# A change to a kernel

A Trainium2 kernel in raw Bass. Each change is traced through the code before it is run; then its result is given, and at the end why.

## The inputs

From the reference program:

~~~python
D_MODEL = 1024
BATCH = 1
SEQ = 512
DEPTH = 2
D_FF = 2816
MLSTM_HEADS = 4
MLSTM_HEAD_DIM = 64
MLSTM_WIDTH = MLSTM_HEADS * MLSTM_HEAD_DIM
MLSTM_CHUNK = 64
SSM_HEADS = 8
SSM_HEAD_DIM = 64
SSM_WIDTH = SSM_HEADS * SSM_HEAD_DIM
SSM_STATE = 128
SSM_GROUPS = 2
SSM_CONV = 4
SSM_CONV_DIM = SSM_WIDTH + 2 * SSM_GROUPS * SSM_STATE
SSM_CHUNK = 128
DIFF_HEADS = 4
DIFF_QK_DIM = 32
DIFF_V_DIM = 64
DIFF_WIDTH = DIFF_HEADS * DIFF_V_DIM
Q_BLOCK = 128
REL_BUCKETS = 32
REL_MAX_DIST = 128
D_MIX = MLSTM_WIDTH + SSM_WIDTH + DIFF_WIDTH
IN_SPLIT_SIZES = (MLSTM_WIDTH, MLSTM_WIDTH, MLSTM_WIDTH, MLSTM_WIDTH, MLSTM_HEADS, MLSTM_HEADS,
                  SSM_WIDTH, SSM_CONV_DIM, SSM_HEADS,
                  2 * DIFF_HEADS * DIFF_QK_DIM, 2 * DIFF_HEADS * DIFF_QK_DIM, DIFF_WIDTH)
D_IN = sum(IN_SPLIT_SIZES)
NORM_EPS = 1e-6
DEPTH_2 = 1
GRID_W = 64
CTX_LEN = 256
MIX_WIDTH = D_MODEL
DN_WIDTH = MIX_WIDTH // 2
DN_HEADS = 4
DN_HEAD_DIM = DN_WIDTH // DN_HEADS
def setup_inputs(seed=0):
    out = dict(first_inputs(seed))
    for name, value in second_inputs(seed + 1).items():
        if name != "x":
            out[name + "_2"] = value
    return out
def setup_inputs(seed=0):
    import zlib
    import numpy as np
    out = dict(_drawn_inputs(seed))
    spreads = {}
    factors = {'ssm_conv_b': 5.277,
     'ctx_2': 6.973,
     'c_ctx_2': 8.0,
     'b_mod_2': 8.0,
     'norm1_2': 8.0,
     'norm2_2': 8.0,
     'a_log_2': 3.73,
     'dn_norm_2': 8.0,
     'pool_scale_2': 4.297,
     'norm_f_2': 2.827}
    for name, (base, spread) in spreads.items():
        noise = np.random.default_rng([zlib.crc32(name.encode()), seed]).standard_normal(out[name].shape)
        drawn = base * np.exp(spread * noise) if base else spread * noise
        out[name] = __import__('jax').numpy.asarray(drawn.astype(out[name].dtype))
    for name, factor in factors.items():
        out[name] = (out[name] * factor).astype(out[name].dtype)
    return out
~~~

## The kernel

This version passes the check below. Parts that the changes do not touch are left out, as marked.

~~~python
import numpy as np
import concourse.bass as bass
import concourse.mybir as mybir
from concourse.alu_op_type import AluOpType as ALU
F32 = mybir.dt.float32
FR = mybir.dt.float32r
U32 = mybir.dt.uint32
ACT = mybir.ActivationFunctionType
AX = mybir.AxisListType.X
T = 512
D = 1024
FF = 2816
# ... lines 13 to 17 left out
SLOT = 2048
CONSTS = ["ident", "one", "b32", "GT", "LE", "LT", "GE", "NEGU", "bd"]
def const_arrays():
# ... lines 21 to 33 left out
    nf = np.maximum(n, 1).astype(np.float32)
# ... lines 35 to 59 left out
    out, at = {}, 0
# ... lines 61 to 67 left out
    def tick(self, key, by=1):
        self.n += by
        assert self.value.setdefault(key, self.n) == self.n, key
        return self.sem, by
    def at(self, key):
        return self.sem, (self.value.get(key, 1) if self.k.counting else self.value[key])
# ... lines 74 to 76 left out
    def tick(self, key, by=1):
        return self.count.tick((self.name, key), by)
    def at(self, key):
        return self.count.at((self.name, key))
# ... lines 81 to 83 left out
    def wait_ge(self, *points):
        for sem, v in points:
            if self.seen.get(sem.name, 0) < v:
                self.seen[sem.name] = v
                self.h.wait_ge(sem, v)
# ... lines 89 to 91 left out
class Ring:
    def __init__(self, k, name, slots, before=None):
        self.slots, self.count, self.released = slots, 0, {}
        self.landed = [k.count(f"{name}{i}") for i in range(len(slots))]
        self.before = before or {}
    def reserve(self, m):
        self.count += m
        return self.count - m
    def load(self, e, n, src, w=SLOT):
# ... lines 101 to 108 left out
    def at(self, n):
        return self.landed[n % len(self.slots)].at(n)
    def slot(self, n, w=SLOT):
# ... lines 112 to 114 left out
def mm3(e, out, l, r, start, stop):
    mm(e, out, l[0], r[0], start, False)
    mm(e, out, l[0], r[1], False, False)
    return mm(e, out, l[1], r[0], False, stop)
def tt(e, out, a, b, op):
    return e.h.tensor_tensor(out, a, b, op)
# ... lines 121 to 124 left out
def stt(e, out, a, s, b, op0, op1):
    return e.h.scalar_tensor_tensor(out, a, s, b, op0, op1)
def act(e, out, a, f, bias=0.0, scale=1.0, acc=None):
    if acc is not None:
        return e.h.activation(out, a, f, bias=bias, scale=scale, accum_out=acc)
    return e.h.activation(out, a, f, bias=bias, scale=scale)
def v3(ap, a):
    return ap.rearrange("p (a b) -> p a b", a=a)
def v4(ap, a, b):
    return ap.rearrange("p (a b c) -> p a b c", a=a, b=b)
class Space:
    def __init__(self, *regions):
        self.regions, self.used = regions, [0] * len(regions)
    def get(self, n):
        n = (n + 7) // 8 * 8
        for i, r in enumerate(self.regions):
            if self.used[i] + n <= r.shape[1]:
                self.used[i] += n
                return r[:, self.used[i] - n:self.used[i]]
        raise MemoryError(n)
# ... lines 145 to 151 stand in the diff
        al = self.al
        self.ring = Ring(self, "w_landed", [al(SLOT) for _ in range(NSLOT)])
        self.kst = al(128 * len(CONSTS))
        self.K = {n: self.kst[:, i * 128:(i + 1) * 128] for i, n in enumerate(CONSTS)}
        self.CO = {n: i * 128 for i, n in enumerate(CONSTS)}
# ... lines 157 to 161 left out
        self.xT = v3(al(4096), 8)
        self.hTf = al(4096)
        self.hT = v3(self.hTf, 8)
        self.rstd = al(512)
# ... lines 166 to 170 left out
        self.two = [al(512), al(512)]
# ... lines 172 to 185 left out
    def at(self, a, n, dt=F32):
        h = self.nc.alloc_sbuf_tensor_at(f"b{self.nbuf}", [128, n], dt, offset=MEM_AT + 4 * a)
        self.nbuf += 1
        self.where[h.name] = a
        return h[:, :]
    def al(self, n):
        a = self.top
        self.top += (n + 7) // 8 * 8
        assert self.top <= self.NM, (self.top, self.NM)
        return self.at(a, n)
    def reset(self, to=None):
        self.top = self.base if to is None else to
    def fr(self, ap):
        return self.at(self.where[ap.tensor.name] + ap.offset, ap.shape[1], FR)
    def parts(self, hi, lo, n=512):
        h, l = v3(self.fr(hi), 8), v3(self.fr(lo), 8)
        return lambda k: (h[:, k, 0:n], l[:, k, 0:n])
    def col(self, n, i=0, w=1):
        return self.cols[:, self.coff[n][0] + i:self.coff[n][0] + i + w]
# ... lines 205 to 209 left out
class Stage:
    def __init__(self, k, kind, name):
        self.k, self.name = k, name
        self.P, self.S, self.V, self.G = (Part(k.count(f"{kind}_{n}"), name) for n in ("sums", "acts", "vecs", "pools"))
        self.ends = []
    def enter(self, e):
        for c, key in self.before.ends:
            e.wait_ge(c.at(key))
# ... lines 218 to 221 left out
class Item:
# ... lines 223 to 228 stand in the diff
        self.ulo = [fr(region[:, 2048 * i + 1024:2048 * i + 2048]) for i in range(3)]
    def add(self, kind, src, w, tag, nf=8):
# ... lines 231 to 250 stand in the diff
        it = self.items[i]
        return self.P.at(("sum", i + 1 if it.kind == "tok" and it.half == 0 else i))
# ... lines 253 to 260 stand in the diff
        e.wait_ge(self.S.at(("hi", i)))
        tt(e, lo, src, hi.bitcast(F32), ALU.subtract).then_inc(*self.V.tick(("lo", i)))
        if self.items[i].half:
            self.k.ring.released[self.items[i].n] = [(self.V, ("lo", i))]
    def fm_pe(self, e, i, bank, n, src, ready, order=range(8)):
        hi, lo, _ = self.views(i)
        e.wait_ge(self.V.at(("lo", i)))
        for k in order:
            e.wait_ge(ready(k))
            t = mm3(e, bank[:, 0:n], (hi[:, k, :], lo[:, k, :]), src(k), k == order[0], k == order[-1])
        t.then_inc(*self.P.tick(("sum", i)))
    def tok_pe(self, e, i, bank, src, ready):
        half = self.items[i].half
        w = [self.views(j) for j in (i - half, i - half + 1)]
        e.wait_ge(self.V.at(("lo", i - half + 1)))
        for t in (2 * half, 2 * half + 1):
            c = slice(t * 128, t * 128 + 128)
            for k in range(8):
                hi, lo, _ = w[k // 4]
# ... lines 280 to 283 left out
        p.then_inc(*self.P.tick(("sum", i)))
    def stat_act(self, e, k, src, there):
        n = src.shape[1]
        out = self.k.two[k % 2] if k else self.k.nacc
        e.wait_ge(there)
        if k > 2:
            e.wait_ge(self.V.at(("add", k - 2)))
        act(e, out[:, 0:n], src, ACT.Square).then_inc(*self.S.tick(("sq", k)))
    def stat_dve(self, e, k, src):
# ... lines 293 to 296 left out
        tt(e, acc, acc, self.k.two[k % 2][:, 0:src.shape[1]], ALU.add).then_inc(*self.V.tick(("add", k)))
    def norm_pe(self, e, bank, n, there):
        e.wait_ge(there)
        mm(e, bank[:, 0:n], self.k.K["one"], self.k.nacc[:, 0:n]).then_inc(*self.P.tick("norm"))
# ... lines 301 to 308 left out
    def scale_act(self, e, n, dst, full=None):
        r = self.k.rstd[:, 0:n]
        e.wait_ge(self.V.at("recip"))
        act(e, r, r, ACT.Sqrt).then_inc(*self.S.tick("rstd"))
        for k in range(8):
            e.wait_ge(self.V.at(("scaled", k)))
            e.h.copy(dst(k)[0], self.norm_tmp(k, n, full)).then_inc(*self.S.tick(("nhi", k)))
    def scale_dve(self, e, n, src, dst, scale_col, shift_col=None, full=None):
        r = self.k.rstd[:, 0:n]
        e.wait_ge(self.S.at("rstd"))
        for k in range(9):
            if k < 8:
                tmp = self.norm_tmp(k, n, full)
                if k > 1:
                    e.wait_ge(self.V.at(("h", k - 2)))
                t = stt(e, tmp, src[:, k, :], scale_col(k), r, ALU.mult, ALU.mult)
                if shift_col is not None:
                    t.then_inc(*self.V.tick(("unshifted", k)))
                    e.wait_ge(self.V.at(("unshifted", k)))
                    t = ts(e, tmp, tmp, shift_col(k), ALU.add)
                t.then_inc(*self.V.tick(("scaled", k)))
            if k:
                j = k - 1
                e.wait_ge(self.S.at(("nhi", j)))
                tt(e, dst(j)[1], self.norm_tmp(j, n, full), dst(j)[0].bitcast(F32), ALU.subtract).then_inc(
                    *self.V.tick(("h", j)))
    def small_pe(self, e, bank, w, n, src):
        hi, lo = (v3(x[:, 128 * w:128 * w + 128], 8) for x in (self.k.swh, self.k.swl))
# ... lines 337 to 351 left out
class Modulation(Stage):
# ... lines 353 to 365 left out
    def bank(self, j):
        return self.k.bank[1 + j % 7]
# ... lines 368 to 416 left out
    def act(self, e):
        k, A, nc = self.k, self.k.A, self.k.nc
        e.h.dma_start(k.cols, A["cols"]).then_inc(*self.dma["cols"].tick(0, 16))
        e.h.dma_start(k.kst, A["k_const"]).then_inc(*self.dma["k_const"].tick(0, 16))
        e.h.dma_start(k.sel[0:4, :], A["k_sel"]).then_inc(*self.dma["k_sel"].tick(0, 16))
        e.h.dma_start(k.rows, A["rows"]).then_inc(*self.dma["rows"].tick(0, 16))
        e.h.dma_start(self.smw, A["smallw"]).then_inc(*self.dma["smallw"].tick(0, 16))
        e.wait_ge(self.dma["cols"].at(0))
        act(e, self.tmp, k.col("c", 0, 16), ACT.Tanh, scale=0.5).then_inc(*self.S.tick("tanh"))
        self.consts(e)
        e.h.dma_start(self.xt0, A["x"].rearrange("(t p) d -> p t d", p=128)).then_inc(*self.dma["x"].tick(0, 16))
        e.h.copy(k.swh, self.smw).then_inc(*self.S.tick("swh"))
        self.evict(e, 1)
        yield
# ... lines 431 to 444 left out
        for dst, at, c, n in ((k.A1, 8, 0, "norm1"), (k.A2, 32, 0, "norm2"), (k.Ac, 8, 1, "norm1")):
# ... lines 446 to 453 left out
        self.raw, self.cn, self.ctmp, self.tile0, self.dst, self.scale = raw, n, tmp, tile0, dst, scale
# ... lines 455 to 477 left out
        act(e, y, x, ACT.Tanh, scale=0.5).then_inc(*self.S.tick(("ctanh", i)))
# ... lines 479 to 499 left out
class Delta(Stage):
    def __init__(self, k, name, nt, kT, Kt, Vt, qT, ab, O, inputs, al=None):
        super().__init__(k, "delta", name)
        al = al or k.al
        self.nt, self.kT, self.Kt, self.Vt, self.qT, self.ab, self.O, self.inputs = nt, kT, Kt, Vt, qT, ab, O, inputs
        w8 = lambda: v3(al(8 * nt), nt)
        self.a, self.beta, self.x, self.e_, self.u, self.d = (w8() for _ in range(6))
        self.nb, self.eg, self.bg, self.tail, self.etot = (w8() for _ in range(5))
# ... lines 508 to 527 left out
    def pe(self, e):
        k, P, S, V, G, K, J = self.k, self.P, self.S, self.V, self.G, self.k.K, self.J
        B, nt, n8 = k.bank, self.nt, 8 * self.nt
# ... lines 531 to 540 left out
        for s in range(nt):
# ... lines 542 to 565 left out
            for lev in range(6):
                for j in J:
# ... lines 568 to 571 left out
                    else:
                        hi = 256 if lev == 0 else 384
# ... lines 574 to 583 left out
            for j in J:
                lo, hi = self.half(j)
# ... lines 586 to 609 left out
    def act(self, e):
        k, P, S, V, G = self.k, self.P, self.S, self.V, self.G
        nt, n8, B = self.nt, 8 * self.nt, k.bank
# ... lines 613 to 616 left out
        act(e, self.e_, self.d, ACT.Exp, scale=-1.0).then_inc(*S.tick("exp"))
# ... lines 618 to 624 left out
        act(e, self.e_, self.e_, ACT.Exp, scale=-1.0).then_inc(*S.tick("bexp"))
# ... lines 626 to 632 left out
        for s in range(nt):
# ... lines 634 to 656 left out
            for j in self.J:
                lo = self.half(j)[0]
# ... lines 659 to 669 left out
    def dve(self, e):
        k, P, S, V, G, K = self.k, self.P, self.S, self.V, self.G, self.k.K
        nt, B = self.nt, k.bank
# ... lines 673 to 702 left out
        for s in range(nt):
# ... lines 704 to 745 left out
            for j in self.J:
                e.wait_ge(P.at((s, j, "state")))
                st = k.ctxS[:, j, :]
                stt(e, st, st, self.sc(self.etot, s, j), B[j][:, 0:128], ALU.mult, ALU.add).then_inc(
                    *V.tick((s, j, "state")))
                if self.qT is not None:
                    o = self.O[:, self.tile(s, j), (j % 4) * 128:(j % 4) * 128 + 128]
                    stt(e, o, B[j][:, 128:256], self.sc(self.eg, s, j), o, ALU.mult, ALU.add).then_inc(
# ... lines 754 to 758 left out
        k, S, V, G = self.k, self.S, self.V, self.G
# ... lines 760 to 773 left out
class Context(Conv):
    def __init__(self, k):
        super().__init__(k, "ctx", "ctx")
        al = k.al
# ... lines 778 to 784 left out
        self.hp = k.parts(k.hTf, k.low, 256)
# ... lines 786 to 788 left out
                       lambda i: self.kT[:, i, :] if i < 4 else self.vT[:, i - 4, :], lambda i: 1.0 if i < 4 else None)
# ... lines 790 to 795 stand in the diff
        for i in range(8):
            self.load_sp(e, i)
        yield
    def bank(self, i):
        return self.k.bank[2 + i % 4]
    def turn(self, m):
        t = m % 2
        src, dst = (self.kT, self.Kt) if m < 2 else (self.vT, self.Vt)
# ... lines 804 to 807 left out
        k, P, S, V = self.k, self.P, self.S, self.V
# ... lines 809 to 834 left out
    def act(self, e):
        k, P, S, V = self.k, self.P, self.S, self.V
        self.enter(e)
        e.h.dma_start(self.ct, k.A["ctx"].rearrange("(t p) d -> p t d", p=128)).then_inc(*self.dma.tick(0, 16))
        for c in range(8):
            if c % 2:
                e.wait_ge(P.at(("fm", c)))
                e.h.copy(self.cT[:, c, :], k.bank[c % 7][:, 0:256]).then_inc(*S.tick(("fm", c)))
            self.stat_act(e, c, self.cT[:, c, :], self.fm_there(c))
        self.scale_act(e, 256, self.hp)
        self.split_act(e, 0)
        self.split_act(e, 1)
        for i in range(8):
            if i + 2 < 8:
                self.split_act(e, i + 2)
            self.put_act(e, i, self.bank(i), P.at(("sum", i)))
            if 0 < i <= 4:
                self.finish_act(e, i - 1)
            self.conv_act(e, i)
        for m in (1, 3):
            e.wait_ge(P.at(("turn", m)))
            e.h.copy(self.turn(m)[1], k.bank[m][:, :]).then_inc(*S.tick(("turn", m)))
        yield
    def dve(self, e):
        k, P, S, V = self.k, self.P, self.S, self.V
# ... lines 860 to 883 left out
class Start(Stage):
    stat_act, stat_dve = Dense.stat_act, Dense.stat_dve
# ... lines 886 to 902 left out
    def act(self, e):
        k, A = self.k, self.k.A
        self.enter(e)
        e.h.dma_start(self.oh[0:32, :], A["k_oh"]).then_inc(*self.dma["k_oh"].tick(0, 16))
        e.h.dma_start(self.rb[0:32, :], A["rel_bias"]).then_inc(*self.dma["rel_bias"].tick(0, 16))
# ... lines 908 to 913 stand in the diff
        self.enter(e)
        for m, (h, c0, n) in enumerate(self.pieces()):
            e.wait_ge(self.P.at(("F", m)), self.dma["k_neg"].at(0))
            tt(e, self.F[:, h, c0:c0 + n], k.bank[m][:, 0:n], self.neg[:, c0:c0 + n], ALU.add).then_inc(
# ... lines 918 to 924 stand in the diff
        e.wait_ge(self.V.at(("F", 7)))
        e.h.dma_start(k.Fd.ap().rearrange("h p x -> p h x"), self.F).then_inc(*self.dma["F_out"].tick(0, 16))
        e.wait_ge(self.dma["F_out"].at(0))
        src = bass.AP(tensor=k.Fd, offset=127, ap=[[639, 128], [128 * 640, 4], [1, 512]])
# ... lines 929 to 1053 stand in the diff
    EARLY, LATE = (0, 1, 6), (7, 2, 3, 4, 5)
    def __init__(self, k, l):
        super().__init__(k, "mix", f"mix{l}")
        al = k.al
        k.reset()
        self.l, self.nt = l, 4
# ... lines 1060 to 1087 left out
        self.hp = k.parts(k.hTf, k.low)
        self.order = self.EARLY + self.LATE
        fr = lambda a: [(k.fr(a[:, i:i + 512]), k.fr(a[:, i + 512:i + 1024])) for i in range(0, a.shape[1] - 1023, 1024)]
        self.opp = dict(zip(self.order, fr(dq) + fr(x) + fr(y[:, 0:1024])))
        self.items = []
# ... lines 1093 to 1099 left out
        for i, (kind, blk) in enumerate((("z", 10), ("z", 11), ("mo", 9))):
            self.add("fm", win[2 + i], SLOT, ("xbc", i))
            self.add("tok", win[blk], SLOT, (kind, i % 2))
        self.add("fm", win[5], SLOT, ("xbc", 3))
        self.np = len(self.items)
# ... lines 1105 to 1125 stand in the diff
            elif i == 1:
                yield "gates", 0
# ... lines 1128 to 1173 left out
                yield "turn", 7
# ... lines 1175 to 1182 stand in the diff
        n = 2 * blk + half
# ... lines 1184 to 1191 left out
    def bank(self, i):
        if i >= self.np:
            return 4 + (i - self.np) % 4
        return 4 + self.nth(i) % 2
# ... lines 1196 to 1210 left out
        k, P, S, V, K, B = self.k, self.P, self.S, self.V, self.k.K, self.k.bank
# ... lines 1212 to 1334 left out
        k, P, S, V, B = self.k, self.P, self.S, self.V, self.k.bank
# ... lines 1336 to 1365 left out
    def diff_act(self, e, n):
        P, S, V, B = self.P, self.S, self.V, self.k.bank
# ... lines 1368 to 1372 left out
        if 2 <= n < 18:
# ... lines 1374 to 1376 left out
            e.h.copy(self.Lg[u % 3][1][:, 0:w], B[6][:, 0:w]).then_inc(*S.tick(("AT", u)))
# ... lines 1378 to 1383 left out
    def diff_dve(self, e, n):
        P, S, V, B = self.P, self.S, self.V, self.k.bank
        if 1 <= n < 17:
# ... lines 1387 to 1395 left out
            stt(e, L[0][:, 0:w], L[0][:, 0:w], m[:, 6:7], L[1][:, 0:w], ALU.mult, ALU.subtract).then_inc(*V.tick(("Aw", u)))
# ... lines 1397 to 1412 left out
    def act(self, e):
        k, P, S, V, B = self.k, self.P, self.S, self.V, self.k.bank
        self.enter(e)
# ... lines 1416 to 1421 stand in the diff
                it = self.items[i]
                if it.kind == "fm":
                    if it.tag[0] == "xbc":
                        e.wait_ge(V.at("xzero"))
                    e.wait_ge(P.at(("sum", i)))
                    e.h.copy(self.put(i), B[self.bank(i)][:, :]).then_inc(*S.tick(("put", i, 0)))
# ... lines 1428 to 1430 left out
                    elif it.tag[0] == "dqk":
# ... lines 1432 to 1434 left out
                        act(e, k.two[0], self.dqk[:, n, :], ACT.Square).then_inc(*S.tick(("dsq", n)))
                else:
                    e.wait_ge(P.at(("sum", i)))
                    b = B[it.half][:, :]
                    src = v4(b, 2, 4) if it.tag[0] == "V1" else v3(b, 2)
                    e.h.copy(self.put(i), src).then_inc(*S.tick(("put", i, 0)))
                    if it.tag[0] == "mo" and it.half:
                        mof = self.mo.rearrange("p a b -> p (a b)")
                        e.wait_ge(S.at(("put", i, 0)))
# ... lines 1444 to 1449 stand in the diff
                act(e, self.d1, self.SPx, ACT.Abs).then_inc(*S.tick("gabs"))
                e.wait_ge(S.at("gabs"))
                act(e, self.e1, self.d1, ACT.Exp, scale=-1.0).then_inc(*S.tick("gexp"))
# ... lines 1453 to 1455 left out
            elif name == "mt":
                e.wait_ge(V.at("mt"))
                act(e, self.em, self.mt, ACT.Exp, scale=-1.0).then_inc(*S.tick("em"))
# ... lines 1459 to 1481 left out
            elif name == "dsum":
                e.wait_ge(V.at(("drec", i)))
                act(e, k.two[1], k.two[1], ACT.Sqrt).then_inc(*S.tick(("drs", i)))
            elif name == "diff":
                self.diff_act(e, i)
            elif name == "xs":
                self.silu_act(e, 7)
                e.wait_ge(P.at(("sum", self.np - 1)))
# ... lines 1490 to 1504 left out
            elif name == "sA":
                h, x = i, i % 2
                if h % 4 == 0:
                    for s in (1, 3):
# ... lines 1509 to 1511 left out
                        e.h.copy(self.CB[:, s, s * 128:512], B[s][:, s * 128:512]).then_inc(*S.tick(("CB", h // 4, s)))
# ... lines 1513 to 1529 left out
            elif name == "snorm" and i == 4:
                e.wait_ge(V.at("srec"))
                act(e, self.sms, self.sms, ACT.Sqrt).then_inc(*S.tick("srs"))
            elif name == "turn":
                e.wait_ge(P.at(("turn", i)))
                e.h.copy(self.op(i)[0], B[self.turn_bank(i)][:, :]).then_inc(*S.tick(("yhi", i)))
            yield
    def silu_act(self, e, n):
        e.wait_ge(self.V.at(("conv", n, 3)))
        act(e, self.xbc[:, n, 3:515], self.cvt[n % 2], ACT.Tanh, scale=0.5).then_inc(*self.S.tick(("ctanh", n)))
# ... lines 1540 to 1543 left out
    def dve(self, e):
        k, P, S, V, K, B = self.k, self.P, self.S, self.V, self.k.K, self.k.bank
        self.enter(e)
        for name, i in self.steps():
            if name == "zero":
                e.h.memset(self.V1[:, :, :, 64:65], 1.0).then_inc(*V.tick("ones"))
            elif name == "xzero":
                e.wait_ge(P.at(("pv", 3)))
# ... lines 1552 to 1557 stand in the diff
            elif name == "sum" and i < self.np:
# ... lines 1559 to 1565 left out
            elif name == "sum":
                c = i - self.np
# ... lines 1568 to 1573 stand in the diff
            elif name in ("gates", "cum", "crow", "mt"):
# ... lines 1575 to 1687 left out
        V, S, l = self.V, self.S, self.l
# ... lines 1689 to 1696 left out
            e.h.tensor_reduce(ms, sq, AX, ALU.add).then_inc(*V.tick((which, "sum")))
# ... lines 1698 to 1715 left out
        k, S, V = self.k, self.S, self.V
# ... lines 1717 to 1729 left out
        S, V = self.S, self.V
# ... lines 1731 to 1735 left out
    def gate_dve(self, e, name):
        k, P, S, V, B = self.k, self.P, self.S, self.V, self.k.bank
# ... lines 1738 to 1774 left out
        elif name == "mt":
# ... lines 1776 to 1783 left out
            tt(e, lam[:, 4:5], lam[:, 2:3], lam[:, 3:4], ALU.subtract).then_inc(*V.tick("lamdiff"))
            e.wait_ge(V.at("lamdiff"))
            ts(e, lam[:, 5:6], lam[:, 4:5], self.lam_init, ALU.add).then_inc(*V.tick("lam"))
class Mixer2(Conv):
    def __init__(self, k):
        super().__init__(k, "mixb", "mixb")
        al = k.al
        k.reset()
        self.nt = 4
        self.qkf = al(4096)
        self.qT, self.kT = v3(self.qkf[:, 0:2048], 4), v3(self.qkf[:, 2048:4096], 4)
        self.gate, self.ab = v3(al(2048), 4), v3(al(64), 4)
# ... lines 1796 to 1803 left out
        self.hp = k.parts(k.hTf, k.low)
# ... lines 1805 to 1808 left out
        self.items = []
        w = k.A["win2"]
# ... lines 1811 to 1816 stand in the diff
    def sp(self, e):
        for i in range(len(self.items)):
            self.load_sp(e, i)
        for g in range(4):
# ... lines 1821 to 1828 stand in the diff
            if i + 2 < len(self.items):
                yield "split", i + 2
            yield "sum", i
            if pend is not None:
# ... lines 1833 to 1847 left out
        it = self.items[i]
        return 2 * it.tag[1] + it.half
    def tok_to(self, i):
        kind, blk, half = self.items[i].tag
# ... lines 1852 to 1855 left out
        src, dst = (self.kT, self.Kt) if m < 4 else (self.vT, self.Vt)
        return [src[:, i, t * 128:t * 128 + 128] for i in range(4)], dst[:, t, :]
    def pe(self, e):
        k, P, S, V, B = self.k, self.P, self.S, self.V, self.k.bank
# ... lines 1860 to 1913 left out
        k, P, S, V, B = self.k, self.P, self.S, self.V, self.k.bank
# ... lines 1915 to 1945 left out
    def dve(self, e):
        k, P, S, V, B = self.k, self.P, self.S, self.V, self.k.bank
        self.enter(e)
        e.h.memset(self.raw, 0.0).then_inc(*V.tick("zero"))
        for name, i in self.steps():
# ... lines 1951 to 1959 left out
            elif name == "gate":
# ... lines 1961 to 1964 left out
                tt(e, g, g, t, ALU.mult).then_inc(*V.tick(("gate", i)))
# ... lines 1966 to 1971 left out
            elif name == "box":
                e.wait_ge(P.at(("pool", i)))
                ts(e, self.poolT[:, i, :], B[2 * (i % 2) + 1][:, :], k.col("psc", i), ALU.mult).then_inc(*V.tick(("pool", i)))
# ... lines 1975 to 1978 left out
class MixerOut(Dense):
    def __init__(self, k, m):
        super().__init__(k, "outb", "outb")
        self.m, self.nt = m, 4
        self.sq, self.ms = k.hTf[:, 0:2048], k.al(16)
        self.op = k.parts(k.hTf, m.qkf)
        self.units()
# ... lines 1986 to 1991 stand in the diff
            self.load_sp(e, i)
# ... lines 1993 to 1996 left out
        k, P, S, V, B = self.k, self.P, self.S, self.V, self.k.bank
# ... lines 1998 to 2008 left out
    def act(self, e):
        k, P, S, V, B = self.k, self.P, self.S, self.V, self.k.bank
        self.enter(e)
        for c in range(16):
            act(e, self.sq[:, 128 * c:128 * c + 128], self.piece(c), ACT.Square, acc=self.ms[:, c:c + 1]).then_inc(
                *S.tick(("ssq", c)))
        e.wait_ge(V.at("recip"))
        act(e, self.ms, self.ms, ACT.Sqrt).then_inc(*S.tick("rstd"))
        self.split_act(e, 0)
        e.wait_ge(S.at(("ssq", 15)))
        for c in range(4):
            e.wait_ge(P.at(("turn", c)))
            e.h.copy(self.op(c)[0], B[c][:, :]).then_inc(*S.tick(("yhi", c)))
        for c in range(4):
            e.h.copy(self.op(4 + c)[0], self.m.poolT[:, c, :]).then_inc(*S.tick(("yhi", 4 + c)))
        self.split_act(e, 1)
        for i in range(8):
            if i + 2 < 8:
                self.split_act(e, i + 2)
            self.stat_act(e, i, k.xT[:, i, :], V.at(("x", i)))
        yield
    def dve(self, e):
        k, P, S, V, B, ms = self.k, self.P, self.S, self.V, self.k.bank, self.ms
# ... lines 2032 to 2060 left out
        al = k.al
# ... lines 2062 to 2064 left out
        self.hp = k.parts(hh, hl)
# ... lines 2066 to 2077 left out
        self.idx, self.ixT = k.memu[:, 0:64], k.memu[:, 64:72]
# ... lines 2079 to 2085 left out
        self.ring = Ring(k, "e_landed", self.slots)
# ... lines 2087 to 2096 left out
        self.ring.before[9] = self.ring.before[10] = [(self.P, ("ht", 7))]
# ... lines 2098 to 2129 left out
        k, P, S, V = self.k, self.P, self.S, self.V
# ... lines 2131 to 2140 left out
        k, P, S, V, B = self.k, self.P, self.S, self.V, self.k.bank
# ... lines 2142 to 2185 left out
        k, P, S, V, B = self.k, self.P, self.S, self.V, self.k.bank
# ... lines 2187 to 2228 left out
        P, V = self.P, self.V
# ... lines 2230 to 2233 left out
        e.h.tensor_copy(self.xeT[pr % 2][:, 0:4, :], v3(self.k.bank[6][:, :], 4)).then_inc(*V.tick(("xT", pr, 0)))
# ... lines 2235 to 2243 left out
        k, P, S, V, B, lg, mx = self.k, self.P, self.S, self.V, self.k.bank, self.lg, self.mx
# ... lines 2245 to 2255 left out
        e.h.tensor_reduce(mx[:, :, 0], lg, AX, ALU.add).then_inc(*V.tick("sum"))
# ... lines 2257 to 2299 left out
        k, P, V, G = self.k, self.P, self.V, self.G
# ... lines 2301 to 2312 left out
class Output(Dense):
# ... lines 2314 to 2323 left out
        k, P, S, V, B = self.k, self.P, self.S, self.V, self.k.bank
# ... lines 2325 to 2335 left out
    def act(self, e):
        k, P, S, V, B = self.k, self.P, self.S, self.V, self.k.bank
        r = k.rstd
        self.enter(e)
        e.wait_ge(V.at("recip"))
        act(e, r, r, ACT.Sqrt).then_inc(*S.tick("rstd"))
        for i in range(4):
            e.wait_ge(P.at(("ot", 2 * i + 1)))
            e.h.copy(self.ot[i][:, 512:1024], B[(2 * i + 1) % 6][:, :]).then_inc(*S.tick(("ot", 2 * i + 1)))
            e.wait_ge(V.at(("ot", 2 * i)), S.at(("ot", 2 * i + 1)))
            e.h.dma_start(k.out_x[i * 128:(i + 1) * 128, :], self.ot[i]).then_inc(*self.dma[i].tick(0, 16))
        yield
    def dve(self, e):
        k, P, S, V, B = self.k, self.P, self.S, self.V, self.k.bank
        self.enter(e)
        self.norm_dve(e, B[7], 512)
        e.wait_ge(S.at("rstd"))
        for c in range(8):
            stt(e, k.hT[:, c, :], k.xT[:, c, :], k.col("normf", c), k.rstd, ALU.mult, ALU.mult).then_inc(
# ... lines 2355 to 2359 left out
def build(nc, A, out_x):
# ... lines 2361 to 2367 left out
    for l in range(2):
        stages.append(FFN(k, 2 * l, f"n1_{l}"))
        stages.append(Mixer(k, l))
        stages[-1].bias_in = start.dma["bias"]
        stages.append(FFN(k, 2 * l + 1, f"n2_{l}"))
    m = Mixer2(k)
    space = Space(m.utf, m.rawf, k.units)
    stages += [m, Delta(k, "mixd", 4, m.kT, m.Kt, m.Vt, m.qT, m.ab, m.O, [], space.get), MixerOut(k, m), Experts(k, m), Output(k)]
# ... lines 2376 to 2381 stand in the diff
            for _ in s.sp(e) or ():
# ... lines 2383 to 2414 left out
def lay_out(i):
    f = lambda a: np.asarray(a)
    o = {}
    def blocks(w, nk, nc_):
        K_, N = w.shape
        a = w.reshape(K_ // (128 * nk), nk, 128, N // nc_, nc_).transpose(3, 0, 2, 1, 4)
        return a.reshape(-1, 128, nk * nc_)
# ... lines 2422 to 2429 stand in the diff
    o["win"] = np.stack([blocks(fm[l], 8, 256) for l in range(2)])
    o["wout"] = np.stack([blocks(f(i["w_out"])[l], 8, 256) for l in range(2)])
    w2 = f(i["w_in_2"])[0]
    o["win2"] = blocks(np.concatenate([w2[:, 0:1536], w2[:, 1552:2576]], 1), 8, 256)
    o["wout2"] = blocks(f(i["w_out_2"])[0], 8, 256)[None]
    o["wmod"] = blocks(f(i["w_mod_2"])[0], 4, 512)
# ... lines 2436 to 2477 left out
def kernel(**inputs):
# ... lines 2479 to 2482 left out
    A = {n[3:]: nc.dram_tensor(n, a.shape, mybir.dt.from_np(a.dtype), kind="ExternalInput").ap()
# ... lines 2484 to 2488 left out
~~~

## The check

Each version is built for the chip and then run in the instruction-level simulator with its race detector on. The run must end, and the outputs must be finite and agree with the reference within bounds. A version can fail by a data race, a semaphore race, a deadlock, NaN or inf, wrong values, a read of memory that it has not written, or a refusal by the build. The simulator fills memory that was never written with NaN and refuses most reads of bytes that still belong to an earlier tile. The race detector takes semaphore waits and drains, with what follows from them, as order. Queue order serves between TensorE's matmuls and transposes, except in the row-tile case below; on another engine it does not order a compute instruction's write after an earlier compute instruction's read, whatever the distance. It also counts as data races, when nothing orders them, two engines on one PSUM bank and 32-partition quadrant, reads included; two matmuls from different row tiles of one tiling mode into one bank and quadrant; and two Pool instructions in which different Q7 cores both read or both write the same 16 partitions, the cores being counted from each operand's start partition. A wait on an engine's compute instruction covers its earlier compute instructions. Most reads of SBUF or PSUM bytes last written under another tensor's name are refused, padding included.

## Change 1, to the kernel above

~~~diff
--- before.py
+++ after.py
@@ -145,7 +145,7 @@
 class Kernel:
     def __init__(self, nc, A, out_x):
         self.nc, self.A, self.out_x, self.counting = nc, A, out_x, True
-        self.counts, self.top, self.where, self.nbuf = {}, 0, {}, 0
+        self.counts, self.top, self.where, self.nbuf, self.unit_log = {}, 0, {}, 0, []
         self.NM = 53000
         self.memu = nc.alloc_sbuf_tensor_at("memu", [128, 192], U32, offset=MEM_AT + 4 * self.NM)
         self.bank = [nc.alloc_psum_tensor(f"ps{i}", [128, 512], F32) for i in range(8)]
@@ -223,6 +223,7 @@
     def __init__(self, kind, n, half, src, tag, nf=8):
         self.kind, self.n, self.half, self.src, self.tag, self.nf = kind, n, half, src, tag, nf
 class Dense(Stage):
+    after, presplit = None, False
     def units(self):
         fr, region = self.k.fr, self.k.units
         self.uhi = [fr(region[:, 2048 * i:2048 * i + 1024]) for i in range(3)]
@@ -231,20 +232,33 @@
         n = self.k.ring.reserve(1)
         for half in range(2):
             self.items.append(Item(kind, n, half, (src, w), (*tag, half), nf))
+    def number(self):
+        log = self.k.unit_log
+        self.g0 = len(log)
+        log += [(self, i) for i in range(len(self.items))]
+    def ahead(self, i):
+        j = i + 2
+        if j < len(self.items):
+            yield "split", j
+        elif self.after is not None:
+            yield "nsplit", j - len(self.items)
+    def first(self):
+        if not self.presplit:
+            yield "split", 0
+            yield "split", 1
     def load_sp(self, e, i):
         it = self.items[i]
         if it.half == 0:
             self.k.ring.load(e, it.n, *it.src)
     def views(self, i):
-        it, u = self.items[i], i % len(self.uhi)
+        it, u = self.items[i], (self.g0 + i) % 3
         slot = self.k.ring.slot(it.n, it.src[1])
         if it.kind == "fm":
             m, src = 8, v3(slot, 8)[:, :, it.half * 128:it.half * 128 + 128]
         elif it.kind == "tok":
             m, src = 4, v3(slot, 8)[:, 4 * it.half:4 * it.half + 4, :]
         else:
-            m = it.nf // 2
-            src = v3(slot, it.nf)[:, it.half * m:it.half * m + m, :]
+            m, src = it.nf, v3(slot, 2 * it.nf)[:, it.half * it.nf:it.half * it.nf + it.nf, :]
         n = m * 128 if it.kind == "down" else 1024
         return v3(self.uhi[u][:, 0:n], m), v3(self.ulo[u][:, 0:n], m), src
     def summed(self, i):
@@ -253,8 +267,9 @@
     def split_act(self, e, i):
         hi, lo, src = self.views(i)
         e.wait_ge(self.k.ring.at(self.items[i].n))
-        if i >= len(self.uhi):
-            e.wait_ge(self.summed(i - len(self.uhi)))
+        if self.g0 + i >= 3:
+            stage, j = self.k.unit_log[self.g0 + i - 3]
+            e.wait_ge(stage.summed(j))
         e.h.copy(hi, src).then_inc(*self.S.tick(("hi", i)))
     def split_dve(self, e, i):
         hi, lo, src = self.views(i)
@@ -790,6 +805,7 @@
         self.items, self.nt = [], 2
         for blk in range(4):
             self.add("fm", k.A["win2"][2 + blk], SLOT, (blk,))
+        self.number()
         self.dma = k.count("in_ctx")
         self.ends = [(self.V, "S0"), (self.S, ("turn", 3)), (self.P, ("turn", 3))]
     def sp(self, e):
@@ -908,6 +924,9 @@
         e.h.dma_start(self.neg, A["k_neg"]).then_inc(*self.dma["k_neg"].tick(0, 16))
         for c in range(8):
             self.stat_act(e, c, k.xT[:, c, :], self.S.at(("sq", 0)) if c else self.before.V.at((self.before.nt - 1, 7, "state")))
+            self.after.pre_act(e, c)
+        for i in range(2):
+            self.after.split_act(e, i)
         yield
     def dve(self, e):
         k = self.k
@@ -918,7 +937,12 @@
                 *self.V.tick(("F", m)))
         for c in range(8):
             self.stat_dve(e, c, k.xT[:, c, :])
-        yield
+            self.after.pre_dve(e, c)
+        for i in range(2):
+            self.after.split_dve(e, i)
+        yield
+    def x_there(self, c):
+        return self.before.V.at((self.before.nt - 1, 7, "state"))
     def pool(self, e):
         k = self.k
         self.enter(e)
@@ -929,125 +953,151 @@
         e.h.dma_start(k.bias4, src).then_inc(*self.dma["bias"].tick(0, 16))
         yield
 class FFN(Dense):
+    GROUPS = (6, 6, 6, 4)
     def __init__(self, k, idx, nm):
         super().__init__(k, "ffn", f"ffn{idx}")
         al = k.al
         k.reset()
         self.nm = nm
         self.hp = k.parts(k.hTf, k.low)
-        self.ahi, self.alo = v3(k.fr(al(12 * 512)), 12), v3(k.fr(al(12 * 512)), 12)
+        self.ahi, self.alo = v3(k.fr(al(6 * 512)), 6), v3(k.fr(al(6 * 512)), 6)
+        self.g = [al(512), al(512)]
         self.units()
         self.items, self.nt = [], 4
-        f0 = 0
-        for grp, nf in enumerate((12, 10)):
-            for f in range(f0, f0 + nf, 2):
+        self.f0 = [0, 6, 12, 18]
+        for grp, nf in enumerate(self.GROUPS):
+            for f in range(self.f0[grp], self.f0[grp] + nf, 2):
                 g, u = k.ring.reserve(1), k.ring.reserve(1)
                 for h in range(2):
                     self.items.append(Item("fm", g, h, (k.A["wg"][idx, f // 2], SLOT), ("gate", f + h)))
                     self.items.append(Item("fm", u, h, (k.A["wu"][idx, f // 2], SLOT), ("up", f + h)))
-            f0 += nf
-            for d in range(8):
-                self.add("down", k.A["wd%d" % grp][idx, d], nf * 128, ("down", grp, d), nf)
+            for d in range(0, 8, 2):
+                n = k.ring.reserve(1)
+                for h in range(2):
+                    self.items.append(Item("down", n, h, (k.A["wd%d" % grp][idx, d // 2], nf * 256), ("down", grp, d + h), nf))
         self.index = {it.tag: i for i, it in enumerate(self.items)}
+        self.number()
         self.ends = [(self.V, ("add", 7)), (self.P, ("sum", len(self.items) - 1))]
     def sp(self, e):
         for i in range(len(self.items)):
             self.load_sp(e, i)
         yield
-    def place(self, i):
+    def bank(self, i):
+        return self.k.bank[i % 4]
+    def read(self, i):
         tag = self.items[i].tag
-        if tag[0] != "down":
-            return 2 * tag[1] - (0 if tag[0] == "gate" else -1) + (8 if tag[1] >= 12 else 0)
-        return 24 + tag[2] + (28 if tag[1] else 0)
-    def place_free(self, p):
-        if p < 24 or 32 <= p < 52:
-            q = p if p < 24 else p - 8
-            return self.V.at(("both" if q % 2 else "silu", q // 2))
-        return self.V.at(("x", 0, p - 24) if p < 32 else ("x", 1, p - 52))
+        return self.V.at(tag if tag[0] == "down" else ({"gate": "g", "up": "both"}[tag[0]], tag[1]))
+    def group(self, f):
+        return min(f // 6, 3)
     def steps(self):
-        n = len(self.items)
-        for i in range(2):
-            yield "split", i
-        yield "norm", 0
-        for i in range(n):
-            if i + 2 < n:
-                yield "split", i + 2
+        yield from self.first()
+        for i in range(len(self.items)):
+            yield from self.ahead(i)
             yield "sum", i
+            if i == 0:
+                yield "norm", 0
+            yield "read", i
+    def pre_act(self, e, k):
+        e.wait_ge(self.before.x_there(k))
+        act(e, self.hp(k)[0], self.k.xT[:, k, :], ACT.Copy, scale=self.k.col(self.nm, k)).then_inc(*self.S.tick(("nhi", k)))
+    def pre_dve(self, e, k):
+        e.wait_ge(self.S.at(("nhi", k)))
+        hi, lo = self.hp(k)
+        stt(e, lo, self.k.xT[:, k, :], self.k.col(self.nm, k), hi.bitcast(F32), ALU.mult, ALU.subtract).then_inc(
+            *self.V.tick(("h", k)))
+    def x_there(self, d):
+        return self.V.at(("down", 3, d))
     def pe(self, e):
         k, P, S, V = self.k, self.P, self.S, self.V
-        self.enter(e)
+        if self.idx0:
+            self.enter(e)
         for name, i in self.steps():
-            it = self.items[i]
             if name == "norm":
                 self.norm_pe(e, k.bank[7], 512, self.before.V.at(("add", 7)))
             elif name == "sum":
-                p = self.place(i)
-                bank = k.bank[p % 7]
-                if p >= 7 and (it.tag[0] != "down" or it.half == 0):
-                    e.wait_ge(self.place_free(p - 7))
+                it = self.items[i]
+                if i >= 4:
+                    e.wait_ge(self.read(i - 4))
+                elif self.before.name[:3] == "ffn":
+                    e.wait_ge(self.before.read(len(self.before.items) - 4 + i))
                 if it.tag[0] != "down":
-                    self.fm_pe(e, i, bank, 512, self.hp, lambda c: V.at(("h", c)))
+                    self.fm_pe(e, i, self.bank(i), 512, self.hp, lambda c: V.at(("h", c)))
                 else:
-                    grp, m = it.tag[1], it.nf // 2
+                    grp = it.tag[1]
                     hi, lo, _ = self.views(i)
                     e.wait_ge(V.at(("lo", i)))
-                    for j in range(m):
-                        f = it.half * m + j
-                        e.wait_ge(V.at(("alo", f + 12 * grp)))
-                        t = mm3(e, bank[:, :], (hi[:, j, :], lo[:, j, :]), (self.ahi[:, f, :], self.alo[:, f, :]),
-                                f == 0, f == it.nf - 1)
+                    for j in range(it.nf):
+                        e.wait_ge(V.at(("alo", self.f0[grp] + j)))
+                        t = mm3(e, self.bank(i)[:, :], (hi[:, j, :], lo[:, j, :]), (self.ahi[:, j, :], self.alo[:, j, :]),
+                                j == 0, j == it.nf - 1)
                     t.then_inc(*P.tick(("sum", i)))
             yield
     def act(self, e):
         k, P, S, V = self.k, self.P, self.S, self.V
         self.enter(e)
         for name, i in self.steps():
-            tag = self.items[i].tag
+            tag = self.items[min(i, len(self.items) - 1)].tag
             if name == "split":
                 self.split_act(e, i)
+            elif name == "nsplit":
+                self.after.split_act(e, i)
             elif name == "norm":
-                self.scale_act(e, 512, self.hp)
-            elif tag[0] == "up":
+                e.wait_ge(V.at("recip"))
+                act(e, k.rstd, k.rstd, ACT.Sqrt).then_inc(*S.tick("rstd"))
+            elif name == "read" and tag[0] == "up":
                 f = tag[1]
-                fi, t = f % 12, k.two[f % 2]
-                e.wait_ge(P.at(("sum", self.index["gate", f])))
+                grp = self.group(f)
+                t, g = k.two[f % 2], self.g[f % 2]
+                e.wait_ge(V.at(("g", f)))
                 if f >= 2:
                     e.wait_ge(V.at(("alo", f - 2)))
-                act(e, t, k.bank[self.place(self.index["gate", f]) % 7][:, :], ACT.Tanh, scale=0.5).then_inc(
-                    *S.tick(("tanh", f)))
+                act(e, t, g, ACT.Tanh, scale=0.5).then_inc(*S.tick(("tanh", f)))
                 e.wait_ge(V.at(("both", f)))
-                if f >= 12:
-                    e.wait_ge(P.at(("sum", self.index["down", 0, 7, 1])))
-                e.h.copy(self.ahi[:, fi, :], t).then_inc(*S.tick(("ahi", f)))
-            elif tag[0] == "down" and tag[1:2] == (1,) and tag[3]:
-                self.stat_act(e, tag[2], k.xT[:, tag[2], :], V.at(("x", 1, tag[2])))
+                if grp:
+                    e.wait_ge(P.at(("sum", self.index["down", grp - 1, 7])))
+                e.h.copy(self.ahi[:, f - self.f0[grp], :], t).then_inc(*S.tick(("ahi", f)))
+            elif name == "read" and tag[0] == "down" and tag[1] == 3:
+                d = tag[2]
+                if self.pre_next:
+                    self.after.pre_act(e, d)
+                self.stat_act(e, d, k.xT[:, d, :], V.at(tag))
             yield
     def dve(self, e):
         k, P, S, V = self.k, self.P, self.S, self.V
         self.enter(e)
         for name, i in self.steps():
-            tag = self.items[i].tag
+            tag = self.items[min(i, len(self.items) - 1)].tag
             if name == "split":
                 self.split_dve(e, i)
+            elif name == "nsplit":
+                self.after.split_dve(e, i)
             elif name == "norm":
                 self.norm_dve(e, k.bank[7], 512)
-                self.scale_dve(e, 512, k.xT, self.hp, lambda c: k.col(self.nm, c))
-            elif tag[0] == "up":
+            elif name == "read" and tag[0] == "gate":
                 f = tag[1]
-                fi, t = f % 12, k.two[f % 2]
-                bg, bu = (k.bank[self.place(self.index[q, f]) % 7] for q in ("gate", "up"))
+                e.wait_ge(P.at(("sum", i)), S.at("rstd"))
+                if f >= 2:
+                    e.wait_ge(V.at(("silu", f - 2)))
+                tt(e, self.g[f % 2], self.bank(i)[:, :], k.rstd, ALU.mult).then_inc(*V.tick(("g", f)))
+            elif name == "read" and tag[0] == "up":
+                f = tag[1]
+                fi, t, g = f - self.f0[self.group(f)], k.two[f % 2], self.g[f % 2]
                 e.wait_ge(S.at(("tanh", f)))
-                stt(e, t, t, 1.0, bg[:, :], ALU.add, ALU.mult).then_inc(*V.tick(("silu", f)))
-                e.wait_ge(V.at(("silu", f)), P.at(("sum", i)))
-                tt(e, t, t, bu[:, :], ALU.mult).then_inc(*V.tick(("both", f)))
+                stt(e, t, t, 1.0, g, ALU.add, ALU.mult).then_inc(*V.tick(("silu", f)))
+                e.wait_ge(V.at(("silu", f)))
+                tt(e, t, t, k.rstd, ALU.mult).then_inc(*V.tick(("scaled", f)))
+                e.wait_ge(V.at(("scaled", f)), P.at(("sum", i)))
+                tt(e, t, t, self.bank(i)[:, :], ALU.mult).then_inc(*V.tick(("both", f)))
                 e.wait_ge(S.at(("ahi", f)))
                 tt(e, self.alo[:, fi, :], t, self.ahi[:, fi, :].bitcast(F32), ALU.subtract).then_inc(*V.tick(("alo", f)))
-            elif tag[0] == "down" and tag[3]:
-                grp, d = tag[1:3]
+            elif name == "read":
+                grp, d = tag[1:]
                 e.wait_ge(P.at(("sum", i)))
                 x = k.xT[:, d, :]
-                stt(e, x, k.bank[self.place(i) % 7][:, :], 0.25, x, ALU.mult, ALU.add).then_inc(*V.tick(("x", grp, d)))
-                if grp:
+                stt(e, x, self.bank(i)[:, :], 0.25, x, ALU.mult, ALU.add).then_inc(*V.tick(tag))
+                if grp == 3:
+                    if self.pre_next:
+                        self.after.pre_dve(e, d)
                     self.stat_dve(e, d, x)
             yield
 class Mixer(Dense):
@@ -1105,21 +1155,23 @@
         self.last_tok = max(i for i, it in enumerate(self.items) if it.kind == "tok")
         for blk in range(4):
             self.add("fm", k.A["wout"][l, blk], SLOT, ("out", blk))
+        self.number()
         self.ends = [(self.V, ("add", 7)), (self.P, ("sum", len(self.items) - 1))]
     def op(self, c):
         return self.opp[c]
+    def x_there(self, c):
+        return self.V.at(("x", c))
     def sp(self, e):
         for i in range(len(self.items)):
             self.load_sp(e, i)
         yield
     def steps(self):
         yield "zero", 0
-        yield "split", 0
-        yield "split", 1
+        yield from self.first()
         yield "norm", 0
         diff = 0
         for i in range(self.np):
-            yield "split", i + 2
+            yield from self.ahead(i)
             yield "sum", i
             if i == 0:
                 yield "small", 0
@@ -1175,8 +1227,7 @@
         for c in (2, 3, 4, 5):
             yield "turn", c
         for i in range(self.np, len(self.items)):
-            if i + 2 < len(self.items):
-                yield "split", i + 2
+            yield from self.ahead(i)
             yield "sum", i
     def put(self, i):
         kind, blk, half = self.items[i].tag
@@ -1416,6 +1467,8 @@
         for name, i in self.steps():
             if name == "split":
                 self.split_act(e, i)
+            elif name == "nsplit":
+                self.after.split_act(e, i)
             elif name == "norm":
                 self.scale_act(e, 512, self.hp)
             elif name == "sum" and i < self.np:
@@ -1444,6 +1497,7 @@
                         act(e, mof, mof, ACT.Tanh, scale=0.5).then_inc(*S.tick("motanh"))
             elif name == "sum":
                 c = i - self.np
+                self.after.pre_act(e, c)
                 self.stat_act(e, c, k.xT[:, c, :], V.at(("x", c)))
             elif name == "gates":
                 e.wait_ge(V.at("SPx"))
@@ -1552,6 +1606,8 @@
                 e.h.memset(self.xbc[:, :, 0:3], 0.0).then_inc(*V.tick("xzero"))
             elif name == "split":
                 self.split_dve(e, i)
+            elif name == "nsplit":
+                self.after.split_dve(e, i)
             elif name == "norm":
                 self.norm_dve(e, B[7], 512)
                 self.scale_dve(e, 512, k.xT, self.hp, lambda c: k.col(f"nm_{self.l}", c))
@@ -1568,6 +1624,7 @@
                 e.wait_ge(P.at(("sum", i)))
                 x = k.xT[:, c, :]
                 tt(e, x, B[self.bank(i)][:, :], x, ALU.add).then_inc(*V.tick(("x", c)))
+                self.after.pre_dve(e, c)
                 self.stat_dve(e, c, x)
             elif name == "small":
                 self.small_dve(e, B[6], 512)
@@ -1811,6 +1868,7 @@
         for blk, kind in ((0, "fm"), (1, "fm"), (6, "gate"), (2, "fm"), (3, "fm"), (7, "gate"), (4, "fm"), (5, "fm"),
                           (8, "ut"), (9, "ut")):
             self.add("fm" if kind == "fm" else "tok", w[blk], SLOT, (kind, blk))
+        self.number()
         self.last_gate = max(i for i, it in enumerate(self.items) if it.tag[0] == "gate")
         self.nbox = k.ring.reserve(4)
         self.ends = [(self.V, "O"), (self.S, ("mT", 3)), (self.P, ("pool", 3))]
@@ -1821,8 +1879,7 @@
             self.k.ring.load(e, self.nbox + g, self.k.A["k_box"][g])
         yield
     def steps(self):
-        yield "split", 0
-        yield "split", 1
+        yield from self.first()
         yield "norm", 0
         pend = None
         for i, it in enumerate(self.items):
@@ -1986,6 +2043,7 @@
         self.items = []
         for blk in range(4):
             self.add("fm", k.A["wout2"][0, blk], SLOT, ("out", blk))
+        self.number()
         self.ends = [(self.V, ("add", 7)), (self.P, ("sum", 7))]
     def sp(self, e):
         for i in range(len(self.items)):
@@ -2376,6 +2434,12 @@
     stages[-2].delta = stages[-4]
     for a, b in zip(stages, stages[1:]):
         b.before = a
+        if a.name[:3] in ("sta", "ffn", "mix") and b.name[:3] in ("ffn", "mix") and a.name != "mixb":
+            a.after, b.presplit = b, True
+        if b.name[:3] == "ffn":
+            b.idx0 = a.name == "start"
+        if a.name[:3] == "ffn":
+            a.pre_next = b.name[:3] == "ffn"
     def sync(h):
         e = Eng(h)
         for s in stages:
@@ -2422,8 +2486,10 @@
     pairs = [("ffn1", 0), ("ffn2", 0), ("ffn1", 1), ("ffn2", 1)]
     o["wg"] = np.stack([blocks(f(i[n + "_w_gate"])[l], 8, 256) for n, l in pairs])
     o["wu"] = np.stack([blocks(f(i[n + "_w_up"])[l], 8, 256) for n, l in pairs])
-    o["wd0"] = np.stack([blocks(f(i[n + "_w_down"])[l, 0:1536], 12, 128) for n, l in pairs])
-    o["wd1"] = np.stack([blocks(f(i[n + "_w_down"])[l, 1536:], 10, 128) for n, l in pairs])
+    two = lambda a: a.reshape(4, 2, 128, -1).transpose(0, 2, 1, 3).reshape(4, 128, -1)
+    for g in range(4):
+        o["wd%d" % g] = np.stack([two(blocks(f(i[n + "_w_down"])[l, 768 * g:768 * g + 768], 6 if g < 3 else 4, 128))
+                                  for n, l in pairs])
     w = f(i["w_in"])
     fm = np.concatenate([w[:, :, 0:512], w[:, :, 1544:2568], w[:, :, 2576:3088], w[:, :, 512:1024],
                          w[:, :, 1032:1544], w[:, :, 3088:3344]], 2)
~~~

### Trace

1. Hunks in order.
   - `Kernel` gains `unit_log`.
   - `Dense` gains `after`, `presplit`, `number`, `ahead` and `first`. `views` picks unit `(g0+i)%3`, and "down" halves become whole output blocks.
   - `split_act` waits on the log entry three back.
   - Context, Mixer, Mixer2 and MixerOut call `number()`.
   - Start and Mixer write the next FFN's `hp` and run its first two splits.
   - FFN is rewritten: groups 6,6,6,4, banks `i%4`, norm after sum 0, `rstd` applied after the matmuls, new `self.g`, and PE `enter` only if `idx0`.
   - `build` sets `after`, `presplit`, `idx0` and `pre_next`.
   - `lay_out` makes wd0 to wd3.

2. Weight layout. For groups 0 to 2, rows 768g:768g+768 give `blocks(.,6,128)` = (8,128,768). `two` gives (4,128,2,768) and then (4,128,1536). The load width is nf*256 = 1536, within SLOT 2048. `v3(slot, 12)[:, half*6:half*6+6]` is exactly one output block. Group 3 slices 2304:3072, clipped to 2816: 512 rows with nk=4, giving (4,128,1024) and width 1024. The unit needs 6*128 = 768 of 1024 columns. Shapes agree.

3. Items. 22 gates, 22 ups and 4*8 downs make 76. Groups 0 to 2 hold 12+8 items, the last 8+8. Since 76%4 = 0, the previous FFN's items 72..75 sit in banks 0..3, and `before.read(len-4+i)` names the same bank for i = 0..3.

4. Do three units rotate safely across stages? Context has g0=0 and 8 items, so FFN0 has g0=8. Its split 0 takes unit 2 and waits on log[5], the Context item last in unit 2. Split 1 takes unit 0 and waits on log[6]. At a later seam, `ahead(n-2)` gives nsplit 0, whose wait is on item n-3 of the current stage, already ahead of it in PE order. For a token item, `summed` moves half 0 to the joint sum. The `lo` write follows the `hi` tick, which followed the PE wait. The aliases are `after`'s own in both write and read, so names match.

5. Can PE without `enter` collide in PSUM? After Mixer, output sums use banks 4..7 and FFN items 0..3 use banks 0..3. Item 0 waits `V.at(("lo", 0))` and then `V.at(("h", 0))` before its first matmul. That pre_dve follows `("x", 0)`, which follows an output sum consuming all eight `op` parts. Each turn eviction feeds those parts; its DVE half is not printed. Bank 7 for norm waits on `before.V.at(("add", 7))`, later on DVE than the read of output 7. After an FFN, `before.read` closes banks 0..3. FFN0 enters normally.

6. Is `hp` overwritten while still read? In FFN1, FFN2's `pre_act(d)` waits on `V.at(("down", 3, d))`, hence on a group 3 down sum. All gate and up sums precede it on PE, so the old `hp` reads are done. In Mixer, projections precede output sums. Where the `op` regions lie is left out; their local names `dq`, `x`, `y` do not show `hTf`. In Start, the wait is the last Delta state, after Context's matmuls.

7. `pre_dve` reads xT just written by DVE. `S.at(("nhi", k))` comes after ACT waited for that V tick, so the read is ordered. Columns reach DVE through the same chain.

8. FFN loop, f=0. DVE `("g",0)` waits on sum 0 and `rstd`. ACT tanh waits on it. `silu` waits on tanh, `scaled` on `silu`, and `both` on `scaled` and sum 1. `ahi` waits on `both` and `alo` on `ahi`. At f=2, `g[0]` is rewritten after `("silu", 0)`, which came after tanh 0 had read it. `two[0]` is rewritten after `("alo", 0)`, which followed ACT's own copy, so the write-after-read holds without queue order. At f=6, `ahi[0]` waits on ("down",0,7), and `alo` inherits that through `S ahi`. At f=21 the last `two[1]` read precedes `("down",3,1)`, on which the square for k=1 waits.

9. `nacc`: norm's matmul stands after sum 0 on PE. The next square into `nacc` waits on ("down",3,0), a later sum. `norm_dve` of the next stage writes `rstd` after DVE's `enter` on `add 7`, which covers DVE's old reads, and after its wait on `norm`.

10. Deadlock? Step 11: ACT split 13 needs sum 10, which needs read(6), already passed. DVE then does `alo 5`. PE item 12 needs lo(12) from step 10, read(8) and alo 0..5. Step 12's split 14 needs sum 11 and its weight load. At step 0 of a later FFN, split 2 needs the previous stage's last sum, and norm needs `add 7` of that stage. In group 3, ACT does `pre_act` before the square and DVE does `pre_dve` before the add, the same order. Ring loads keep reservation order, and `released` is set by whichever stage splits half 1. No cycle.

11. The FFN kinds share semaphores, and FFN2's early ticks fall among FFN1's. Each counter still has one engine as incrementer and values follow trace order. Could a key repeat? The old ("scaled", k) of `scale_dve` is gone from FFN, so `("scaled", f)` is unique within it.

12. Arithmetic: the norm is a per-token factor, tokens lie along the free dimension, and `rstd` is [128,512]. The gate gets it before tanh and the up once, as `t*rstd*bank`; 0.25 is unchanged. Legality: `ACT.Copy` with a [128,1] scale and immediate bias fits func(scale*in+bias), which the Trainium skill's ScalarE page gives as the operand form. The skill's activation-tables page gives some function ids special Prelu, Copy and Reciprocal operand handling, so some builder doubt remains. DVE operations take one PSUM input each.

13. Space: FFN falls from 12288 to 7168 columns beside the units. `mixb` takes `presplit` from ffn3, and its own `after` stays None, since `a.name != "mixb"` bars it.

14. Weighing: no printed line yields a certain fault. The riskiest new access is PE writing banks 0..3 without `enter`, closed by `V.at(("h", c))` and `before.read`. What remains is unseen aliasing of `hTf` or `k.low` in Mixer or Start, and the Copy form. The forecast is a pass.

Verdict before the run: it passes the check (chance of passing: 77 in 100).

### Result

The version passed the check. It also gave the right result on a Trainium2 chip.

## Why change 1 passed

A near version deadlocked:

~~~text
DeadlockException: Deadlock detected!
simulate(): machine quiescent with 51 timeline(s) still parked — deadlock:
  core 0 I-11815: parked on SemWait { wait: SyncWait { sync_type: semaphore, id: 145, ant_name: Some("mixb_vecs"), wait_mode: sem_ge_imm, wait_value: Some(162), wait_reg: None }, receive_overhead_ns: 8 }
  core 0 I-13263: parked on SemWait { wait: SyncWait { sync_type: semaphore, id: 137, ant_name: Some("ffn_vecs"), wait_mode: sem_ge_imm, wait_value: Some(15), wait_reg: None }, receive_overhead_ns: 29 }
~~~

From that version to this one:

~~~diff
--- before.py
+++ after.py
@@ -997,4 +997,5 @@
             if i == 0:
                 yield "norm", 0
+            yield "read", i
     def pre_act(self, e, k):
         e.wait_ge(self.before.x_there(k))
@@ -1036,5 +1037,5 @@
         self.enter(e)
         for name, i in self.steps():
-            tag = self.items[i].tag
+            tag = self.items[min(i, len(self.items) - 1)].tag
             if name == "split":
                 self.split_act(e, i)
@@ -1044,5 +1045,5 @@
                 e.wait_ge(V.at("recip"))
                 act(e, k.rstd, k.rstd, ACT.Sqrt).then_inc(*S.tick("rstd"))
-            elif tag[0] == "up":
+            elif name == "read" and tag[0] == "up":
                 f = tag[1]
                 grp = self.group(f)
@@ -1056,5 +1057,5 @@
                     e.wait_ge(P.at(("sum", self.index["down", grp - 1, 7])))
                 e.h.copy(self.ahi[:, f - self.f0[grp], :], t).then_inc(*S.tick(("ahi", f)))
-            elif tag[0] == "down" and tag[1] == 3:
+            elif name == "read" and tag[0] == "down" and tag[1] == 3:
                 d = tag[2]
                 if self.pre_next:
@@ -1066,5 +1067,5 @@
         self.enter(e)
         for name, i in self.steps():
-            tag = self.items[i].tag
+            tag = self.items[min(i, len(self.items) - 1)].tag
             if name == "split":
                 self.split_dve(e, i)
@@ -1073,5 +1074,5 @@
             elif name == "norm":
                 self.norm_dve(e, k.bank[7], 512)
-            elif tag[0] == "gate":
+            elif name == "read" and tag[0] == "gate":
                 f = tag[1]
                 e.wait_ge(P.at(("sum", i)), S.at("rstd"))
@@ -1079,5 +1080,5 @@
                     e.wait_ge(V.at(("silu", f - 2)))
                 tt(e, self.g[f % 2], self.bank(i)[:, :], k.rstd, ALU.mult).then_inc(*V.tick(("g", f)))
-            elif tag[0] == "up":
+            elif name == "read" and tag[0] == "up":
                 f = tag[1]
                 fi, t, g = f - self.f0[self.group(f)], k.two[f % 2], self.g[f % 2]
@@ -1090,5 +1091,5 @@
                 e.wait_ge(S.at(("ahi", f)))
                 tt(e, self.alo[:, fi, :], t, self.ahi[:, fi, :].bitcast(F32), ALU.subtract).then_inc(*V.tick(("alo", f)))
-            elif tag[0] == "down":
+            elif name == "read":
                 grp, d = tag[1:]
                 e.wait_ge(P.at(("sum", i)))
~~~

The easiest place to break is `rstd`, since this change puts the norm after sum 0 and makes the first gate read depend on it. DVE waits `e.wait_ge(P.at(("sum", i)), S.at("rstd"))`. ACT produces `rstd` only after `e.wait_ge(V.at("recip"))`, and `norm_dve` on DVE is what leads to `recip`. So DVE must meet "norm" before the first gate read. In the passing version `steps` yields "sum", then "norm" for `i == 0`, then `yield "read", i`, and the DVE branch tests `name == "read" and tag[0] == "gate"`.

In the near version the branch was `elif tag[0] == "gate"` with no "read" step, so it fired on "sum", 0, ahead of "norm". DVE waited for `rstd`, ACT for `recip`, and `recip` stood behind the DVE wait. The Trainium skill's TensorE and PSUM pages give VectorE and ScalarE strict FIFO queues, so neither could step past. The cycle itself follows from the code. The message shows a parked wait on `ffn_vecs` at 15, likely downstream of that blocked DVE queue in the first FFN. It does not name the pair, and the ticks inside `norm_dve` are not printed. The `mixb_vecs` wait at 162 is in a later stage and is likely only a consequence.

The trace in hindsight. The forecast was right. Steps 8 and 10 carried the pass: step 8 named "`("g",0)` waits on sum 0 and `rstd`", and step 10 checked for cycles. Neither set the DVE order "norm" before "read", 0 against the chain `rstd` to `recip`, so the nearest deadlock was left unclosed. The recounts hold: 76 items, units 2 and 0 for FFN0 with log[5] and log[6], and 7168 columns. Steps 5 and 6 rested partly on left-out turn and `op` lines. The pass settles the `hTf` aliasing doubt for the simulator, and the chip's right result shows that the `ACT.Copy` form with a column scale works there.

To carry over. When a normalisation moves behind the first matmul, check in each in-order engine's emitted sequence that the step producing the scale comes before the first step that waits on it, following the chain through the other engine.
